# A change to a kernel

A Trainium2 kernel in Tile. Each change is traced through the code before it is run; then its result is given, and at the end why.

## The inputs

From the reference program:

~~~python
D_MODEL = 1024
BATCH = 1
SEQ = 128
DEPTH = 1
DEC_BATCH = 1
DEC_SEQ = 1024
PAST_LEN = 128
GRID_W = 64
N_DIR = 2
RWKV_HEADS = 8
RWKV_HEAD_DIM = 64
RWKV_WIDTH = RWKV_HEADS * RWKV_HEAD_DIM
DECAY_LORA = 64
ICLR_LORA = 64
GATE_LORA = 128
MLSTM_HEADS = 4
MLSTM_HEAD_DIM = 128
MLSTM_WIDTH = MLSTM_HEADS * MLSTM_HEAD_DIM
MLSTM_CHUNK = 64
D_FF = 2816
RMS_EPS = 1e-6
RWKV_GN_EPS = 64e-5
MLSTM_GN_EPS = 1e-5
DECAY_SCALE = 0.606531
RWKV_COLS = 3 * RWKV_WIDTH + N_DIR * DECAY_LORA + N_DIR * ICLR_LORA + GATE_LORA
MLSTM_COLS = 4 * MLSTM_WIDTH + 2 * N_DIR * MLSTM_HEADS
GATE_COLS = 2 * D_MODEL
IN_COLS = RWKV_COLS + MLSTM_COLS + GATE_COLS
kernel_name = 'bidir_rwkv7_mlstm_prefix_dit_step'
_first_inputs = setup_inputs
_narrow_inputs = setup_inputs
~~~

The reference program's inputs, by name, type and shape:

~~~text
x_prompt: float32 [1, 128, 1024]
x_sample: float32 [1, 1024, 1024]
c: float32 [1, 1024]
state_rwkv: float32 [1, 1, 2, 8, 64, 64]
state_mlstm_C: float32 [1, 1, 2, 4, 128, 128]
state_mlstm_n: float32 [1, 1, 2, 4, 128]
state_mlstm_m: float32 [1, 1, 2, 4]
c_ctx: float32 [1024]
ada_w: float32 [1, 1024, 6144]
ada_b: float32 [1, 6144]
norm_g: float32 [1, 4, 1024]
w_in: float32 [1, 1024, 6032]
rwkv_mu: float32 [1, 1920]
rwkv_w0: float32 [1, 2, 512]
rwkv_w_up: float32 [1, 2, 64, 512]
rwkv_a0: float32 [1, 2, 512]
rwkv_a_up: float32 [1, 2, 64, 512]
rwkv_g_up: float32 [1, 128, 512]
rwkv_kk_scale: float32 [1, 512]
rwkv_k_a: float32 [1, 512]
rwkv_r_k: float32 [1, 8, 64]
rwkv_lnx_g: float32 [1, 512]
rwkv_lnx_b: float32 [1, 512]
mlstm_conv: float32 [1, 3, 3, 1024]
mlstm_gate_b: float32 [1, 2, 2, 4]
mlstm_gn_g: float32 [1, 512]
w_branch_rwkv: float32 [1, 512, 1024]
w_branch_mlstm: float32 [1, 512, 1024]
w_out: float32 [1, 1024, 1024]
ffn_up: float32 [1, 1024, 5632]
ffn_conv: float32 [1, 3, 3, 2816]
ffn_conv_b: float32 [1, 2816]
ffn_down: float32 [1, 2816, 1024]
~~~

## The kernel

This version passes the check below. Parts that the changes do not touch are left out, as marked.

~~~python
from contextlib import ExitStack
import numpy as np
import concourse.bass as bass
import concourse.tile as tile
from concourse import mybir
F32 = mybir.dt.float32
F32R = mybir.dt.float32r
AF = mybir.ActivationFunctionType
ALU = mybir.AluOpType
PSUM = bass.MemoryType.PSUM
DRAM = bass.MemoryType.DRAM
T = 1152
NB = 9
G3 = 384
D = 1024
LC = 64
# ... lines 17 to 21 left out
PARAM_ROWS = [
    ("ada_b", 48), ("norm_g", 32), ("rwkv_mu", 15), None, ("rwkv_w0", 8), ("rwkv_a0", 8), ("rwkv_kk_scale", 4),
    ("rwkv_k_a", 4), ("rwkv_r_k", 4), ("rwkv_lnx_g", 4), ("rwkv_lnx_b", 4), ("mlstm_gn_g", 4), ("mlstm_conv", 72),
    ("ffn_conv", 198), ("ffn_conv_b", 22),
]
def conv_taps(v, raw, acc, w):
    img = raw[:, 128:T].rearrange("p (r c) -> p r c", c=64)
    out = acc[:, 128:T].rearrange("p (r c) -> p r c", c=64)
    for i in (-1, 0, 1):
        for j in (-1, 0, 1):
# ... lines 32 to 38 left out
            if i == 0:
                o = acc[:, max(0, -j):128 - max(0, j)]
                v.scalar_tensor_tensor(o, raw[:, max(0, j):128 - max(0, -j)], wt, o, op0=ALU.mult, op1=ALU.add)
# ... lines 42 to 44 left out
def _body(tc, ctx, A, O, dbg, stop):
    nc = tc.nc
    class Ordered:
        def __init__(self, eng):
            self.eng, self.on = eng, False
        def __getattr__(self, name):
            f = getattr(self.eng, name)
            return (lambda *a, **k: tc.keep_in_program_order(f(*a, **k))) if self.on else f
    v, s, gp, pe, sy = (Ordered(e) for e in (nc.vector, nc.scalar, nc.gpsimd, nc.tensor, nc.sync))
    pdma, adma, wdma = gp.dma_start, s.dma_start, s.dma_start
    def dma(*a):
        return sy.dma_start(*a)
    def pinned(it):
        for e in (v, s, gp, sy):
            e.on = True
        next(it)
        for e in (v, s, gp, sy):
            e.on = False
    dpool = ctx.enter_context(tc.tile_pool(name="dram", bufs=1, space=DRAM))
    def dram(name, shape):
        if name in dbg:
            return dbg[name]
        return dpool.tile(list(shape), F32, name=name)
    def pool(name, bufs, stack=None):
        return (stack or ctx).enter_context(tc.tile_pool(name=name, bufs=bufs))
# ... lines 70 to 73 left out
    def banks(**kw):
        pst[0].close()
        pst[0] = ExitStack()
        for nm, n in kw.items():
            rings[nm] = pst[0].enter_context(tc.tile_pool(name=nm, bufs=n, space=PSUM))
    def psg(shape, name="pg"):
        return rings["pg"].tile(shape, F32, tag="pg", name=name)
    def pss(shape, name="ps"):
        return rings["ps"].tile(shape, F32, tag="ps", name=name)
    def psf(shape, name="pf"):
        return rings["pf"].tile(shape, F32, tag="pf", name=name)
    ctx.callback(lambda: pst[0].close())
    banks(pg=3, ps=5)
    def xrows(b):
        return A["x_prompt"][0] if b == 0 else A["x_sample"][0][128 * (b - 1):128 * b]
    KRd = dram("KRd", [2, NCH, 4, 128, 128])
    BKd = dram("BKd", [2, NCH, 4, 128, 128])
    Vd = dram("Vd", [2, T, 4, 64])
    Ad = dram("Ad", [2, 288, 1024])
    Xtd = dram("Xtd", [2, 288, 1024])
    Xnd = dram("Xnd", [2, 288, 1024])
    bond = dram("bond", [4, 128, T])
    sgdd = dram("sgdd", [128, T])
    yrd = dram("yrd", [4, 128, T])
    qkd = dram("qkd", [NB, 128, 8, 128])
    vmd = dram("vmd", [NB, 128, 4, 128])
    sod = dram("sod", [NB, 128, 4, 128])
# ... lines 101 to 107 stand in the diff
    x1d = dram("x1d", [NB, 128, D])
    grd = dram("grd", [2, 2, D])
    wp = pool("wp", 2)
    zsc = ExitStack()
    zst = [pool("zst", 3, zsc)]
    st0 = ExitStack()
# ... lines 114 to 120 left out
    def load_x(b):
        xt = xp.tile([128, D], F32, name="xt", tag="xt", bufs=NB)
        dma(xt, xrows(b))
        xts.append(xt)
    ident = cst.tile([128, 128], F32, name="ident")
    gp.memset(ident, 0.0)
    gp.affine_select(ident, ident, pattern=[[-1, 128]], compare_op=ALU.not_equal, fill=1.0, base=0,
                     channel_multiplier=1)
    sel = cst.tile([128, 2], F32, name="sel")
    gp.memset(sel, 0.0)
    for j in range(4):
        gp.affine_select(sel, sel, pattern=[[-1, 2]], compare_op=ALU.not_equal, fill=1.0, base=-32 * j,
                         channel_multiplier=1)
    eps6 = cst.tile([128, 1], F32, name="eps6")
    gp.memset(eps6, 1e-6)
    mhalf = cst.tile([128, 8], F32, name="mhalf")
    gp.memset(mhalf, -0.5)
# ... lines 138 to 140 left out
    def load_params(b0, b1, dma_, row):
        rows = {b: row[:, 128 * (b - b0):128 * (b - b0) + 128] for b in range(b0, b1)}
        gp.memset(row[:, 0:128 * (b1 - b0)], 0.0)
        pos = 0
        for item in PARAM_ROWS:
            if item is None:
# ... lines 147 to 151 left out
            src = ap.rearrange(f"{ax} -> ({ax})").rearrange("(b p) -> b p", p=128)
            off[nm] = pos
            done = 0
            while done < n:
                b, r = divmod(pos, 128)
                m = min(n - done, 128 - r)
                if b0 <= b < b1:
                    dma_(rows[b][r:r + m, :], src[done:done + m])
                done += m
# ... lines 161 to 166 left out
    load_params(0, 1, pdma, prow.tile([128, 128], F32, name="prow"))
    prow2 = prow.tile([128, 384], F32, name="prow2")
    def P(nm, i=0, n=1):
        return par[:, off[nm] + i:off[nm] + i + n]
    ones = cst.tile([128, 128], F32, name="ones")
    gp.memset(ones, 1.0)
    blk = cst.tile([128, 128], F32, name="blk")
    gp.memset(blk, 0.0)
    gp.memset(blk[0:64, 0:64], 1.0)
    gp.memset(blk[64:128, 64:128], 1.0)
    msk = cst.tile([128, 2, 128], F32, name="msk")
    gp.memset(msk, 1.0)
    for h in range(2):
        r = slice(64 * h, 64 * h + 64)
        for d in range(2):
            for inc in range(2):
                sgn = 1 if d == 0 else -1
                gp.affine_select(msk[r, d, 64 * inc:64 * inc + 64], msk[r, d, 64 * inc:64 * inc + 64],
                                 pattern=[[sgn, 64]], compare_op=ALU.is_ge, fill=0.0,
# ... lines 186 to 192 left out
    def mod_cols(c0, n, na, aw_, rowpool, ps_):
        rows = []
        for c in range(c0, c0 + n, 512):
# ... lines 196 to 206 left out
            rows.append(row)
# ... lines 208 to 212 left out
        v.tensor_tensor(modT[:, b0:b0 + nb, :], pt,
                        P("ada_b", b0, nb).unsqueeze(2).to_broadcast([128, nb, 2]), op=ALU.add)
    def ng(i):
        return P("norm_g", 8 * i, 8).unsqueeze(2).to_broadcast([128, 8, 2])
    def make_scale(name, blk0, i, plus):
        t_ = cst.tile([128, 8, 2], F32, name=name)
        v.scalar_tensor_tensor(t_, modT[:, blk0:blk0 + 8, :], plus, ng(i), op0=ALU.add, op1=ALU.mult)
        return t_
    def rows_out(i, src):
        for c in range(2):
            dma(grd[i, c].rearrange("(k p) -> p k", p=128), src[:, :, c])
    def rows_in(i, tiles):
        for c, t_ in enumerate(tiles):
            dma(t_, grd[i, c:c + 1, :].to_broadcast([128, D]))
# ... lines 227 to 241 left out
    def mods1b(f, row):
# ... lines 243 to 245 left out
        v.tensor_tensor(modT[:, f:f + 9:8, :], pt, par[:, off["ada_b"] + f:off["ada_b"] + f + 9:8].unsqueeze(2)
                        .to_broadcast([128, 2, 2]), op=ALU.add)
        v.scalar_tensor_tensor(sc1[:, f, :], modT[:, 8 + f, :], 1.0, P("norm_g", f).to_broadcast([128, 2]),
                               op0=ALU.add, op1=ALU.mult)
    def rstd_of(src, dst, eps, n):
        s.activation(dst, src, AF.Sqrt, bias=eps[:src.shape[0]], scale=1.0 / n)
        v.reciprocal(dst, dst)
    ssx = crp.tile([128, NB], F32, name="ssx")
    def norm_x(g):
        g3 = slice(3 * g, 3 * g + 3)
        for b in range(3 * g, 3 * g + 3):
            sq = xp.tile([128, D], F32, name="sq", tag="sq", bufs=2)
            if g == 1:
                v.scalar_tensor_tensor(sq, xts[b], 1.0, xts[b], op0=ALU.mult, op1=ALU.mult,
                                       accum_out=ssx[:, b:b + 1])
            else:
                s.activation(sq, xts[b], AF.Square, accum_out=ssx[:, b:b + 1])
# ... lines 263 to 265 left out
    def mod_x(g, fs=range(8)):
        for f in fs:
# ... lines 268 to 273 left out
            for a, b, c in ((0, 1, 0), (1, 3, 1)) if g == 0 else ((0, 3, 1),):
# ... lines 275 to 277 left out
                else:
                    s.activation(hf[:, a:b], pt[:, a:b], AF.Identity, scale=sc1[:, f, c:c + 1],
                                 bias=sh1[:, f, c:c + 1])
            hf = hf.rearrange("p a b -> p (a b)")
            hi, lo = (AS[g][:, i, f] for i in range(2))
            if dve:
                s.activation(hi, hf, AF.Copy)
            else:
                v.tensor_copy(hi, hf)
            (gp if f in (2, 5) else v).tensor_tensor(lo, hf, hi.bitcast(F32), op=ALU.subtract)
# ... lines 288 to 299 stand in the diff
        else:
            hi = pool_.tile([128, nk, ncol], F32R, name="whi", tag=tag + "hi", bufs=bufs)
            lo = pool_.tile([128, nk, ncol], F32R, name="wlo", tag=tag + "lo", bufs=bufs)
# ... lines 303 to 308 stand in the diff
    def mm_split(out, wt, at, nk):
        i, last = 0, 3 * nk - 1
        for (hw, ha) in PARTS:
            for k in range(nk):
                pe.matmul(out, wt(hw, k), at(ha, k), start=(i == 0), stop=(i == last))
                i += 1
    def gemm_part(w2, g, evac, ncol=128, nk=8, ps_=None):
        pt = (ps_ or psg)([128, G3])
        mm_split(pt[:ncol], lambda h, k: w2[h][:, k, :], lambda h, k: AS[g][:, h, k, :], nk)
        evac(g, pt)
    def gemm_block(src, evac, nk=8, ncol=128, ps_=None):
        w2 = split_w([kp(src)], nk, ncol)
        for g in range(3):
            gemm_part(w2, g, evac, ncol, nk, ps_)
    w_in = A["w_in"][0]
# ... lines 324 to 326 left out
    v.tensor_scalar(hmu, P("rwkv_mu", 0, 15), 0.5, None, op0=ALU.mult)
    v.tensor_scalar(omu, P("rwkv_mu", 0, 15), -1.0, 1.0, op0=ALU.mult, op1=ALU.add)
    oka = cst.tile([128, 4], F32, name="oka")
    SEG = ((0, 128), (128, T))
    def zr_evac(i, raw, dst):
        def evac(g, pt):
            s.activation(raw[:, G3 * g:G3 * g + G3], pt, AF.Copy)
            s.activation(dst[:, G3 * g:G3 * g + G3], pt, AF.Identity, scale=omu[:, i:i + 1])
        return evac
    def zr_shift(i, raw, dst):
        for a, b in SEG:
            v.scalar_tensor_tensor(dst[:, a + 1:b], raw[:, a:b - 1], hmu[:, i:i + 1], dst[:, a + 1:b],
                                   op0=ALU.mult, op1=ALU.add)
            v.scalar_tensor_tensor(dst[:, a:b - 1], raw[:, a + 1:b], hmu[:, i:i + 1], dst[:, a:b - 1],
                                   op0=ALU.mult, op1=ALU.add)
    def zr_block(i, dst):
        raw = stage()
        gemm_block(w_in[:, 128 * i:128 * i + 128], zr_evac(i, raw, dst))
        zr_shift(i, raw, dst)
# ... lines 346 to 348 left out
    rws = [xp.tile([128, T], F32, name=f"raw{i}") for i in (12, 13)]
    twd, zad = stage(), stage()
    first = [(split_w([kp(w_in[:, 128 * i:128 * i + 128])], 8, 128), zr_evac(i, raw, x))
             for i, raw, x in zip((12, 13), rws, (twd, zad))]
    rows.append(mods1(1))
    norm_x(0)
    pts = [psg([128, G3]) for _ in first]
    for f in range(9):
# ... lines 357 to 363 left out
        if f < 6:
            rows.append(mods1(f + 2))
# ... lines 366 to 368 left out
        if f == 2:
            for b in range(6, NB):
# ... lines 371 to 373 left out
        for (w2, _), pt in zip(first, pts):
            for i, (hw, ha) in enumerate(PARTS):
                pe.matmul(pt, w2[hw][:, f - 1, :], AS[0][:, ha, f - 1, :], start=(f == 1 and i == 0),
                          stop=(f == 8 and i == 2))
    for (_, ev), pt in zip(first, pts):
        ev(0, pt)
    for g in range(1, 3):
        mod_x(g)
        for w2, ev in first:
            gemm_part(w2, g, ev)
    load_params(1, 4, pdma, prow2)
    for i, raw, x in zip((12, 13), rws, (twd, zad)):
        zr_shift(i, raw, x)
# ... lines 387 to 399 left out
    gp.memset(rst, 1.0)
    gp.memset(rst[:, :, 0:1], 0.0)
    def stack(x, name):
        xs = []
        for d in range(2):
# ... lines 405 to 408 left out
            xs.append(xd)
        return xs
    v.tensor_scalar(oka, P("rwkv_k_a", 0, 4), -1.0, 1.0, op0=ALU.mult, op1=ALU.add)
# ... lines 412 to 414 left out
    sgd = stage()
# ... lines 416 to 418 left out
    def solve(r, d, e, spare=None):
        NI = 96
        q = slice(NI * r, NI * r + NI)
        edma = pdma if e is gp else dma
        Lf = sp.tile([NI, 1024], F32, name="La", tag="L", bufs=3)
        Xf = sp.tile([NI, 1024], F32, name="Lb", tag="L", bufs=3) if spare is None else spare[:NI, :1024]
# ... lines 425 to 430 left out
        for j in range(31) if d == 0 else range(31, 0, -1):
# ... lines 432 to 434 left out
            e.tensor_tensor(t3, L[:, j, i].unsqueeze(2).to_broadcast([NI, n, m]),
                            X[:, j:j + 1, c].to_broadcast([NI, n, m]), op=ALU.mult)
# ... lines 437 to 455 left out
    def zm_o(f):
        so = stage()
# ... lines 458 to 474 left out
    def zm_qk(f):
        raw = stage()
# ... lines 477 to 490 left out
    FILL = [[(zm_o, 0), (zm_qk, 0), (zm_gates, 0), (zm_qk, 1)],
# ... lines 492 to 495 left out
    for p in range(4):
        pc = slice(128 * p, 128 * p + 128)
        wraw = stage()[:, 0:512]
        wup = [pp.tile([128, 4, 128], F32R, name=f"wup{i}", tag=f"wup{i}") for i in range(2)]
        for i, nm in enumerate(("rwkv_w_up", "rwkv_a_up")):
# ... lines 501 to 513 left out
        sq = pp.tile([128, T], F32, name="sqk", tag="zmisc")
        s.activation(sq, kt, AF.Square, scale=P("rwkv_kk_scale", p))
        for g in range(3):
            gs = slice(G3 * g, G3 * g + G3)
            pt = pss([128, G3], "ptss")
            pe.matmul(pt, blk, sq[:, gs], start=True, stop=True)
            v.tensor_scalar(kk[:, gs], pt, 1e-24, None, op0=ALU.max)
        s.activation(kk, kk, AF.Ln)
        s.activation(kk, kk, AF.Exp, scale=-0.5)
        v.scalar_tensor_tensor(kk, kt, P("rwkv_kk_scale", p), kk, op0=ALU.mult, op1=ALU.mult)
        kds = pp.tile([128, T], F32, name="kds", tag="kds")
        rf = rst.rearrange("p c t -> p (c t)")
        for d in range(2):
            Am = pp.tile([128, NCH, LC], F32, name="Am", tag="zmisc")
            cs_ = pp.tile([128, T], F32, name="cs", tag="cs")
            at_ = pp.tile([128, T], F32, name="at", tag="at")
            for g in range(3):
# ... lines 531 to 534 left out
                s.activation(cs_[:, gs], pt, AF.Sigmoid, bias=P("rwkv_w0", 4 * d + p))
# ... lines 536 to 538 left out
                s.activation(at_[:, gs], pt, AF.Sigmoid, bias=P("rwkv_a0", 4 * d + p))
            for g in range(3):
# ... lines 541 to 551 left out
                s.activation(KR[:, :, 1, :], cs, AF.Exp, scale=-DECAY)
                s.activation(cs, cs, AF.Exp, scale=DECAY)
                e0 = LC - 1 if d == 0 else 0
                f0 = 0 if d == 0 else LC - 1
                for n, c, st in wl_pos(d, g):
                    v.tensor_copy(WL[:, n, d, p:p + 1] if st is None else WL[:, n, d, p:p + 1][:, ::st],
# ... lines 558 to 565 left out
                v.tensor_scalar(kx, at, P("rwkv_k_a", p), oka[:, p:p + 1], op0=ALU.mult, op1=ALU.add)
# ... lines 567 to 590 left out
            elif p > 0:
                solve(p - 1, d, gp)
            if d == 0:
                fill = iter(FILL[p])
                fn, f = next(fill)
                fn(f)
        vst = pp.tile([128, NB, 128], F32, name="vst", tag="zmisc")
# ... lines 598 to 605 left out
        v.scalar_tensor_tensor(kds, rt, P("rwkv_r_k", p), kds, op0=ALU.mult, op1=ALU.mult)
# ... lines 607 to 609 left out
            pe.matmul(pt, blk, kds[:, gs], start=True, stop=True)
            v.tensor_tensor(vt[:, gs], pt, vt[:, gs], op=ALU.mult)
        dma(bond[p], vt)
        for fn, f in fill:
            fn(f)
    stp.close()
# ... lines 616 to 631 stand in the diff
                    pe.matmul(pt, w2s[f][hw][:, k, :], AS[g][:, ha, k, :], start=(n == 0), stop=(n == 23))
                    if n == 11:
                        yield
                s.activation(sg[:, G3 * g:G3 * g + G3], pt, AF.Tanh, scale=0.5)
                if g == 2:
                    adma(sgz[f], sg)
                yield
# ... lines 639 to 645 stand in the diff
    yhp = pool("yh", 1, mpc)
    ysum = yhp.tile([128, NCH, 4, 64], F32, name="ysum", tag="yh")
    mk = pool("mk", 1, mpc)
# ... lines 649 to 654 stand in the diff
    ABs = [[ysp.tile([128, 4, 2, LC], F32, name=f"AB{d}{i}") for i in range(2)] for d in range(2)]
    for d in range(2):
        for i in range(2):
            v.memset(TTs[d][i], 0.0)
            for h in range(2):
                gp.memset(ABs[d][i][64 - 64 * h:128 - 64 * h, :, h, :], 0.0)
    cp = pool("scan", 2, cpc)
# ... lines 662 to 664 left out
    def new_suv(n):
        suv = cp.tile([128, 2, 2, 2, 4, LC], F32, name="suv", tag="suv", bufs=2)
        for d in range(2):
            c = ORDER[n][d]
            for h in range(2):
                r = slice(64, 128) if h == 0 else slice(0, 64)
                src = Vd[h, c * LC:c * LC + LC].rearrange("t p n -> t (p n)")
                pdma(suv[r, d, h].rearrange("t x p n -> t x (p n)"),
                     src.unsqueeze(1).to_broadcast([64, 2, 4 * LC]))
# ... lines 674 to 679 left out
    def init_state(st, suv):
        if st is None:
            for h in range(2):
                gp.memset(suv[64 * h:64 * h + 64, :, h, 0], 0.0)
# ... lines 684 to 688 left out
        for h in range(2):
            hr = slice(64 * h, 64 * h + 64)
            v.tensor_copy(suv[hr, :, h, 0], pt[hr])
    class Front:
        pass
# ... lines 694 to 700 stand in the diff
        q.BK = cp.tile([128, 4, 128], F32, name="BKs", tag="BKs")
        dma(q.BK, BKd[d, c].rearrange("p k n -> k p n"))
        q.TT = TTs[d][n % 2]
        q.AB = ABs[d][n % 2]
        q.XN = cp.tile([128, 4, 32], F32, name="XN", tag="XN", bufs=4)
# ... lines 706 to 708 left out
        for h in range(2):
# ... lines 710 to 712 left out
            pdma(q.XN[64 * h + f0:64 * h + f0 + 32], xn[:, c, h, d].rearrange("p s t -> s p t"))
        return q
    def scores(n, d, q):
        f0 = 32 * d
        f1 = 32 - f0
        sc_ = [psf([128, 4, 128], f"psc{h}") for h in range(2)]
        for p, h, hr in HP:
            pe.matmul(sc_[h][:, p, :], q.BK[hr, p, :], q.KA[hr, p, h, :], start=True, stop=True)
        pt = psf([128, 4, 128], "pbk")
        for p in range(4):
            pe.transpose(pt[:, p, :], q.BK[:, p, :], ident)
        q.A0 = cp.tile([128, 4, 32], F32, name="A0", tag="A0")
        for h in range(2):
            hr = slice(64 * h, 64 * h + 64)
            orr = slice(64 - 64 * h, 128 - 64 * h)
            a0 = 64 * h + f0
            s.activation(q.A0[a0:a0 + 32], sc_[h][a0:a0 + 32, :, f1:f1 + 32], AF.Copy)
            v.tensor_tensor(q.KA[orr, :, h, :], sc_[h][orr], msk[orr, d:d + 1, :].to_broadcast([64, 4, 128]),
                            op=ALU.mult)
            v.tensor_tensor(q.AB[hr, :, h, :], sc_[h][hr, :, 64:128],
                            msk[hr, d:d + 1, 64:128].to_broadcast([64, 4, 64]), op=ALU.mult)
        q.BT = cp.tile([128, 4, 128], F32, name="BT", tag="BT", bufs=3)
        s.activation(q.BT, pt, AF.Copy)
    def merge(qs):
        HT = cp.tile([128, 4, 32], F32, name="HT", tag="HT")
        pt = psf([128, 4, 32], "pmh")
        for d, q in enumerate(qs):
# ... lines 740 to 744 left out
        yield
        pt = psf([128, 4, 32], "pmt")
        for d, q in enumerate(qs):
# ... lines 748 to 752 left out
        for d, q in enumerate(qs):
            f1 = 32 - 32 * d
            for h in range(2):
                a0 = 64 * h + 32 * d
                s.activation(q.TT[a0:a0 + 32, :, h, f1:f1 + 32], pt[a0:a0 + 32], AF.Copy, scale=-1.0)
        yield
    def back(n, qs, suv, suv_next, parts):
        pt = pss([128, 2, 4, LC], "pP")
        for d, q in enumerate(qs):
            for p, h, hr in HP:
                pe.matmul(pt[hr, d, p, :], q.KA[:, p, h, 0:64], suv[:, d, h, 0, p, :], start=True, stop=True)
        Pm = cp.tile([128, 2, 4, LC], F32, name="Pm", tag="Pm", bufs=1)
        s.activation(Pm, pt, AF.Copy, scale=-1.0)
        next(parts)
        pt = pss([128, 2, 4, LC], "pU")
        for d, q in enumerate(qs):
# ... lines 769 to 772 left out
        next(parts)
        pn = pss([128, 2, 4, LC], "pN")
        for d, q in enumerate(qs):
            for p, h, hr in HP:
                pe.matmul(pn[hr, d, p, :], q.BT[:, p, 64 * h:64 * h + 64], suv[:, d, h, 1, p, :],
                          start=True, stop=True)
        sn = cp.tile([128, 2, 4, LC], F32, name="sn", tag="sn2", bufs=1)
        for h in range(2):
            hr = slice(64 * h, 64 * h + 64)
# ... lines 782 to 787 stand in the diff
                pe.matmul(py[hr, d, p, :], q.KA[:, p, h, 64:128], suv[:, d, h, 0, p, :], start=True, stop=False)
                pe.matmul(py[hr, d, p, :], q.AB[:, p, h, :], suv[:, d, h, 1, p, :], start=False, stop=True)
        for d in range(2):
            c = ORDER[n][d]
            if c not in seen:
# ... lines 793 to 796 left out
        next(parts)
        return sn
    def finish_ctx(sn):
        pt = pss([128, 2, 4, 64], "pfs")
        for d in range(2):
            for p, h, hr in HP:
                pe.matmul(pt[hr, d, p, :], sn[hr, d, p, :], ident[hr, hr], start=True, stop=True)
        so = rp.tile([128, 2, 4, 64], F32, name="so", tag="yt")
        v.tensor_copy(so, pt)
        for d in range(2):
            dma(O["s_rwkv"][0, 0, d].rearrange("(p h) i j -> (h i) p j", h=2), so[:, d])
    gup = rp.tile([128, 512], F32, name="gup", bufs=1)
    dma(gup, A["rwkv_g_up"][0])
    def rpost(b):
        bs = slice(128 * b, 128 * b + 128)
        y = ysum[:, 2 * b:2 * b + 2].rearrange("t c p n -> t (c p) n")
        sgd = rp.tile([128, 128], F32, name="sgd2", tag="sgd2", bufs=2)
        dma(sgd, sgdd[:, bs])
        mu = rp.tile([128, 8], F32, name="ymu", tag="ymu", bufs=2)
        v.tensor_reduce(mu, y, axis=mybir.AxisListType.X, op=ALU.add)
        v.tensor_scalar(mu, mu, -1.0 / 64, None, op0=ALU.mult)
# ... lines 818 to 833 stand in the diff
        pt = psf([128, 4, 128], "pgt")
        for c in range(2):
            for p in range(4):
                for h in range(2):
# ... lines 838 to 848 stand in the diff
    def gates():
        gi = mg.tile([128, 128], F32, name="gi")
        gf = mg.tile([128, 128], F32, name="gf")
        gp.memset(gi, 0.0)
        gp.memset(gf, 0.0)
        for d in range(2):
            for t_, o in ((gi, 0), (gf, 8)):
                dma(t_[64 * d:64 * d + 36], gtd[o + 4 * d:o + 4 * d + 4].rearrange("h (c t) -> (h c) t", t=128))
        yield
        bb = mg.tile([128, 128], F32, name="bb")
        v.scalar_tensor_tensor(bb, gf, -1.0, gf, op0=ALU.mult, op1=ALU.max)
        s.activation(bb, bb, AF.Exp, scale=-1.0)
        s.activation(bb, bb, AF.Ln, bias=ones[:, 0:1])
# ... lines 862 to 864 left out
        GG = mg.tile([128, 128], F32, name="GG")
# ... lines 866 to 876 left out
        yield
        rrs, m0s = [], []
        for d in range(2):
            rr = mg.tile([4, NB, 2], F32, name=f"rr{d}")
            dma(rr, red[d].rearrange("(h c) x -> h c x", c=NB))
            rrs.append(rr)
            m0 = mg.tile([4, 1], F32, name=f"m0{d}")
            dma(m0, A["state_mlstm_m"][0, 0, d].unsqueeze(1))
            m0s.append(m0)
        yield
        for d, (rr, m0) in enumerate(zip(rrs, m0s)):
            mm = mg.tile([4, NB + 2], F32, name=f"mm{d}")
            mpv = mg.tile([4, NB], F32, name=f"mpv{d}")
            v.tensor_scalar(mm[:, 0:1], rr[:, 0, 1:2], 0.0, rr[:, 0, 0:1], op0=ALU.max, op1=ALU.add)
            dma(O["s_m"][0, 0, d].unsqueeze(1), mm[:, 0:1])
            gp.memset(mpv[:, 0:1], 0.0)
# ... lines 893 to 902 left out
        gp.memset(mc, 0.0)
        for d in range(2):
            dma(mc[64 * d:64 * d + 36], mpd[d].rearrange("h c -> (h c)").unsqueeze(1))
        yield
        mx = mg.tile([128, 1], F32, name="mx")
        v.tensor_tensor(mx, mc, bG[:, 1:2], op=ALU.max)
        Ms = GG
        v.tensor_scalar(Ms, GG, mc, None, op0=ALU.max)
        em = bb
        v.tensor_tensor(em, bb, Ms, op=ALU.add)
        s.activation(em, em, AF.Exp, scale=-1.0)
        LSC = -0.5 * float(np.log(128.0))
        mcs = mg.tile([128, 1], F32, name="mcs")
        v.tensor_scalar(mcs, mc, LSC, None, op0=ALU.add)
        it = lf
        s.activation(it, Ms, AF.Exp, scale=-1.0, bias=mcs)
        dc = mg.tile([128, 1], F32, name="dc")
        v.tensor_tensor(dc, mc, mx, op=ALU.subtract)
# ... lines 921 to 928 stand in the diff
            pt = psf([128, 128], "pgt")
            pe.transpose(pt, t_, ident)
            if i == 0:
                v.tensor_scalar(o, pt, LSC, None, op0=ALU.add)
                v.tensor_scalar(gg, gg, mx, None, op0=ALU.subtract)
                s.activation(gg, gg, AF.Exp)
            else:
# ... lines 936 to 958 stand in the diff
    zq = zg_groups(list(range(NZ0, 16)))
    st0 = state_load()
    fr = {n: [loads(n, d) for d in range(2)] for n in range(2)}
    for d in range(2):
        scores(0, d, fr[0][d])
    for _ in merge(fr[0]):
# ... lines 965 to 988 stand in the diff
        return
    mp = pool("ms", 2, mpc)
    mf = pool("mf", 2, mpc)
    mbig = mf.tile([128, 2, 128], F32, name="mbig", bufs=1)
    gp.memset(mbig, 0.0)
    for d in range(2):
        sgn = 1 if d == 0 else -1
        gp.affine_select(mbig[:, d], mbig[:, d], pattern=[[sgn, 128]], compare_op=ALU.is_ge, fill=BIG,
                         base=0, channel_multiplier=-sgn)
    if stop == "yr":
        mpc.close()
        return
    banks(pg=2, ps=2, pf=2)
    h0 = mp.tile([128, 4, 128], F32, name="h0", tag="h0", bufs=1)
    hsum = []
    seen, Ss = set(), {}
    def hs_of(c):
        if c == 0:
            return h0
        if not hsum:
            hsum.append(yhp.tile([128, NB - 1, 4, 128], F32, name="hsum", tag="yh"))
        return hsum[0][:, c - 1]
    def pair(name):
        return pss([128, 2, 512], name)[:, :, 0:260].rearrange("p q (j n) -> p q j n", n=130)
    def cols(t_, d, c):
# ... lines 1014 to 1041 stand in the diff
                pe.matmul(pp_[:, h, :], q.qk[:, 4 + h, :], q.qk[:, h, :], start=True, stop=True)
            Ss[c] = mp.tile([128, 4, 128], F32, name="S", tag="S", bufs=8)
            s.activation(Ss[c], pp_, AF.Copy)
        pk = psf([128, 4, 128], "pmk")
        for h in range(4):
            pe.transpose(pk[:, h, :], q.qk[:, 4 + h, :], ident)
# ... lines 1048 to 1053 stand in the diff
        d, c = q.d, q.c
        CN2 = mp.tile([128, 4, 130], F32, name="CN", tag=f"CN{d}")
        gp.tensor_tensor(CN2[:, :, 0:129], CN[:, :, 0:129],
                         decb[:, 36 * d:36 * d + 36].rearrange("p (h c) -> p h c", c=NB)[:, :, c]
                         .unsqueeze(2).to_broadcast([128, 4, 129]), op=ALU.mult)
        pn = pair("pmN")
        for h in range(4):
            o = pn[:, h // 2, h % 2, 0:129]
            pe.matmul(o, q.MI[:, 0, h, :], q.vx[:, h, 0:129], start=True, stop=False)
            pe.matmul(o, q.MI[:, 1, h, :], CN[:, h, 0:129], start=False, stop=True)
        pc = pair("pmC")
        for h in range(4):
            pe.matmul(pc[:, h // 2, h % 2, 0:129], q.kw[:, h, :], q.vx[:, h, 0:129], start=True, stop=True)
        den = mp.tile([128, 2, 2], F32, name="den", tag="den")
        dn = pn[:, :, :, 128]
        v.tensor_tensor(den, dn, cols(gT[1], d, c).rearrange("p (q j) -> p q j", j=2), op=ALU.max)
# ... lines 1070 to 1072 left out
        if c not in seen:
            for h in range(4):
                s.activation(hs[:, h // 2, h % 2, :], pn[:, h // 2, h % 2, 0:128], AF.Copy,
                             scale=den[:, h // 2, h % 2:h % 2 + 1])
# ... lines 1077 to 1081 left out
                                       op0=ALU.mult, op1=ALU.add)
        C4 = CN2.rearrange("p (q j) n -> p q j n", j=2)[:, :, :, 0:129]
        v.tensor_tensor(C4, pc[:, :, :, 0:129], C4, op=ALU.add)
        return CN2
    def mfinish(c):
        h3 = hs_of(c)
# ... lines 1088 to 1103 stand in the diff
            pe.transpose(pt[:, h, :], h3[:, h, :], ident)
# ... lines 1105 to 1110 stand in the diff
        CN = mp.tile([128, 4, 130], F32, name="CN", tag=f"CN{d}")
        if cn is None:
            gp.memset(CN, 0.0)
            return CN
        pt = psf([128, 4, 128], "pmi")
        for h in range(4):
# ... lines 1117 to 1122 left out
    def state_loads(d):
        cn = mf.tile([128, 4, 128], F32, name="cn0", tag="sqm")
        adma(cn, A["state_mlstm_C"][0, 0, d].rearrange("h v k -> v h k"))
        nr = mf.tile([4, 128], F32, name="nr0", tag="nr0")
        adma(nr, A["state_mlstm_n"][0, 0, d])
        return cn, nr
    def state_out(d, CN):
# ... lines 1130 to 1132 left out
        co = mf.tile([128, 4, 128], F32, name="co", tag="sqm")
        v.tensor_copy(co, pt)
        dma(O["s_C"][0, 0, d].rearrange("h v k -> v h k"), co)
        pt = psf([4, 128], "pmo2")
        pe.transpose(pt, CN[:, :, 128], ident)
        no = mf.tile([4, 128], F32, name="no", tag="nr0")
        v.tensor_copy(no, pt)
        dma(O["s_n"][0, 0, d], no)
# ... lines 1141 to 1157 stand in the diff
        done = c in seen
        CNs[d] = mback(qs[i], CNs[d])
# ... lines 1160 to 1187 stand in the diff
    mpc.close()
    zsc.close()
    zst[0] = pool("zst3", 3, zsc)
    with tc.tile_pool(name="br", bufs=1) as bp, tc.tile_pool(name="brl", bufs=2) as bl:
        ys = [bp.tile([128, 2, 4, T], F32R, name="y2" + nm) for nm in "mr"][::-1]
        def load_y(y2, src, dma_):
            for k in range(4):
                dma_(y2[:, 1, k].bitcast(F32), src[k])
                s.activation(y2[:, 0, k], y2[:, 1, k].bitcast(F32), AF.Copy)
                v.tensor_tensor(y2[:, 1, k], y2[:, 1, k].bitcast(F32), y2[:, 0, k].bitcast(F32), op=ALU.subtract)
        load_y(ys[0], yrd, pdma)
        fill(80)
        load_y(ys[1], ymd, dma)
        banks(pg=5, ps=3)
        wb = (A["w_branch_rwkv"][0], A["w_branch_mlstm"][0])
        for f in range(8):
            w2 = split_w([kp(w[:, 128 * f:128 * f + 128]) for w in wb], 8, 128)
            mod_cols(128 * (16 + 3 * f), 384, 128,
                     lambda: stage()[:, 0:D].rearrange("p (k n) -> p k n", k=8), bl, pss)
            sgs = []
            for i in range(2):
                t_ = bl.tile([128, T], F32, name=f"sg{i}", tag="sg", bufs=3)
                dma(t_, sgz[8 * i + f])
                sgs.append(t_)
            for g in range(3):
# ... lines 1213 to 1218 left out
                gp.tensor_tensor(m, m, sgs[1][:, gs], op=ALU.add)
                s.activation(AS[g][:, 0, f, :], m, AF.Copy, scale=0.5)
# ... lines 1221 to 1232 left out
    def modulate(pool, xh, b, scale, shift, AS):
        g, o = divmod(b, 3)
        c = 0 if b == 0 else 1
        for q in range(2):
# ... lines 1237 to 1241 left out
            for j in range(4):
                f = 4 * q + j
                if b == NB - 1 and j % 2:
                    s.activation(hf[:, j, :], pt[:, j, :], AF.Identity, scale=scale[:, f, c:c + 1],
                                 bias=shift[:, f, c:c + 1])
                else:
                    v.tensor_scalar(hf[:, j, :], pt[:, j, :], scale[:, f, c:c + 1], shift[:, f, c:c + 1],
# ... lines 1249 to 1252 left out
            (v if b == NB - 1 else gp).tensor_tensor(lo, hf, hi.bitcast(F32), op=ALU.subtract)
    with tc.tile_pool(name="wo", bufs=1) as wop, tc.tile_pool(name="wot", bufs=2) as wt:
        gr = rows_in(0, [wop.tile([128, D], F32, name=f"grow{c}") for c in range(2)])
        wo2 = [split_w([A["w_out"][0][128 * k:128 * k + 128].unsqueeze(1)], 1, D, wop, f"wo{k}", 1) for k in range(8)]
        def wo_mm(pts, blocks):
            for k in range(8):
                for b in blocks:
                    g, o = divmod(b, 3)
                    for q in range(2):
                        for i, (ha, hw) in enumerate(((0, 0), (0, 1), (1, 0))):
# ... lines 1263 to 1265 left out
        for blocks in ((0, 1),) + tuple((b,) for b in range(2, NB)):
            pts = {b: [psg([128, 512], "pwo") for q in range(2)] for b in blocks}
            wo_mm(pts, blocks)
            for b in blocks:
# ... lines 1270 to 1274 left out
                for q in range(2):
                    pt = pts[b][q]
                    s.activation(ob[:, 512 * q:512 * q + 512], pt, AF.Square, accum_out=ss[:, q:q + 1])
# ... lines 1278 to 1284 left out
                s.activation(ob, xt, AF.Square, accum_out=s2)
# ... lines 1286 to 1297 left out
    with tc.tile_pool(name="fa", bufs=1) as fa:
        acc = fa.tile([128, NB, D], F32, name="facc")
        with tc.tile_pool(name="ff", bufs=NG + 1) as fp, tc.tile_pool(name="fc", bufs=1) as fc, \
                tc.tile_pool(name="wd", bufs=NG + 1) as wdp:
            uas = {}
            def up_act(i):
                raw = fc.tile([128, T], F32, name="uraw", tag="uraw")
                ua = fc.tile([128, T], F32, name="ua", tag="ua")
                def evac(g, pt):
                    gs = slice(G3 * g, G3 * g + G3)
                    s.activation(raw[:, gs], pt, AF.Copy)
                    s.activation(ua[:, gs], pt, AF.Identity, scale=P("ffn_conv", 22 * 4 + i),
                                 bias=P("ffn_conv_b", i))
                gemm_block(up[:, 128 * i:128 * i + 128], evac)
                conv_taps(v, raw, ua, lambda t: P("ffn_conv", 22 * t + i))
# ... lines 1313 to 1324 left out
            def out_norm(b):
                sq = fc.tile([128, D], F32, name="sq3", tag="uraw")
# ... lines 1327 to 1330 left out
                else:
                    for q in range(2):
                        qs = slice(512 * q, 512 * q + 512)
# ... lines 1334 to 1338 left out
            def out_sum(b, rs):
                x, y = x3[b // 3][:, b % 3, :], x3[b // 3][:, 3 + b % 3, :]
                out = O["y_prompt"][0] if b == 0 else O["y_sample"][0][128 * (b - 1):128 * b]
                for q in range(2):
                    qs = slice(512 * q, 512 * q + 512)
# ... lines 1344 to 1350 left out
            for r, idx in enumerate(ROUNDS):
                fs, wds = [], []
# ... lines 1353 to 1369 left out
                for b in range(NB):
                    bs = slice(128 * b, 128 * b + 128)
                    for q in range(2):
                        qs = slice(512 * q, 512 * q + 512)
# ... lines 1374 to 1397 left out
def kernel(**inputs):
# ... lines 1399 to 1402 left out
    for name in _INS:
        a = np.ascontiguousarray(inputs[name])
        arrays[f"in_{name}"] = a
        A[name] = nc.dram_tensor(f"in_{name}", a.shape, mybir.dt.from_np(a.dtype), kind="ExternalInput").ap()
# ... lines 1407 to 1411 left out
~~~

## The check

Each version is built for the chip and then run in the instruction-level simulator with its race detector on. The run must end, and the outputs must be finite and agree with the reference within bounds. A version can fail by a data race, a semaphore race, a deadlock, NaN or inf, wrong values, a read of memory that it has not written, or a refusal by the build. The simulator fills memory that was never written with NaN and refuses most reads of bytes that still belong to an earlier tile. Tile gives a tile its slot at its first write; tiles of one tag take their slots in the order in which the code first writes them, while other ready work may be reordered; a deadlock over slots is found when the kernel is built.

## Change 1, to the kernel above

~~~diff
--- before.py
+++ after.py
@@ -101,7 +101,7 @@
     gtd = dram("gtd", [16, T])
     red = dram("red", [2, 36, 2])
     mpd = dram("mpd", [2, 4, NB])
-    Mrd = dram("Mrd", [2, 2, 36, 128])
+    Mrd = dram("Mrd", [2, NB, 2, 4, 128])
     dcd = dram("dcd", [2, 36])
     ymd = dram("ymd", [4, 128, T])
     sgz = dram("sgz", [16, 128, T])
@@ -288,12 +288,14 @@
     def stage():
         return zst[0].tile([128, T], F32, name="zraw", tag="zraw")
     nsplit = [0]
-    def split_w(srcs, nk, ncol, pool_=None, tag="w", bufs=2):
+    def load_w(srcs, nk, ncol):
         raw = wp.tile([128, nk, ncol], F32, name="wraw", tag="wlo", bufs=4)
         n = nk // len(srcs)
         for i, src in enumerate(srcs):
             (dma if nsplit[0] < 3 else wdma)(raw[:, n * i:n * i + n], src)
         nsplit[0] += 1
+        return raw
+    def split_raw(raw, nk, ncol, pool_=None, tag="w", bufs=2):
         if pool_ is None:
             hi = wp.tile([128, nk, ncol], F32R, name="whi", tag="whi", bufs=2)
             lo = wp.tile([128, nk, ncol], F32R, name="wlo", tag="wlo", bufs=4)
@@ -303,6 +305,8 @@
         s.activation(hi, raw, AF.Copy)
         v.tensor_tensor(lo, raw, hi.bitcast(F32), op=ALU.subtract)
         return hi, lo
+    def split_w(srcs, nk, ncol, *a):
+        return split_raw(load_w(srcs, nk, ncol), nk, ncol, *a)
     def kp(src):
         return src.rearrange("(k p) n -> p k n", p=128)
     PARTS = ((0, 0), (0, 1), (1, 0))
@@ -616,16 +620,21 @@
     if stop in ("prep", "sol"):
         return
     def zg_groups(fs):
-        w2s = {}
+        w2s, raws = {}, {}
         def load(f):
-            w2s[f] = split_w([kp(w_in[:, 3984 + 128 * f:4112 + 128 * f])], 8, 128)
+            raws[f] = load_w([kp(w_in[:, 3984 + 128 * f:4112 + 128 * f])], 8, 128)
+        def split(f):
+            w2s[f] = split_raw(raws.pop(f), 8, 128)
         for i, f in enumerate(fs):
             if f not in w2s:
                 load(f)
+                split(f)
             sg = stage()
             for g in range(3):
-                if g == 1 and i + 1 < len(fs):
+                if g == 0 and i + 1 < len(fs):
                     load(fs[i + 1])
+                if g == 2 and i + 1 < len(fs):
+                    split(fs[i + 1])
                 pt = psg([128, G3])
                 ops = [(h, k) for h in PARTS for k in range(8)]
                 for n, ((hw, ha), k) in enumerate(ops):
@@ -639,7 +648,7 @@
     def fill(n):
         for _ in range(n):
             next(zq, None)
-    banks(pg=2, ps=3, pf=3)
+    banks(pg=1, ps=3, pf=4)
     zsc.close()
     zst[0] = pool("zst2", 2, zsc)
     mpc = ExitStack()
@@ -649,6 +658,7 @@
     gT = [mk.tile([128, 128], F32, name=f"gT{i}") for i in range(3)]
     decb = mk.tile([128, 72], F32, name="decb")
     rp = pool("rpost", 1, mpc)
+    hp = pool("hp", 4, mpc)
     cpc = ExitStack()
     ysp = pool("ysp", 1, cpc)
     TTs = [[ysp.tile([128, 4, 2, LC], F32, name=f"TT{d}{i}") for i in range(2)] for d in range(2)]
@@ -694,7 +704,7 @@
     def loads(n, d):
         c = ORDER[n][d]
         q = Front()
-        q.KA = cp.tile([128, 4, 2, 128], F32, name="KA", tag="KA", bufs=4)
+        q.KA = hp.tile([128, 4, 2, 128], F32, name="KA", tag="KA")
         for h in range(2):
             hr = slice(64 * h, 64 * h + 64)
             dma(q.KA[hr, :, h, :], KRd[d, c, :, hr].rearrange("p k n -> k p n"))
@@ -782,6 +792,7 @@
             v.tensor_tensor(sn[hr], pn[hr], suv[hr, :, h, 0], op=ALU.add)
             wl = WL[hr, n].unsqueeze(3).to_broadcast([64, 2, 4, LC])
             v.tensor_tensor(sn[hr] if suv_next is None else suv_next[hr, :, h, 0], sn[hr], wl, op=ALU.mult)
+        next(parts)
         py = pss([128, 2, 4, LC], "pY")
         for d, q in enumerate(qs):
             for p, h, hr in HP:
@@ -818,16 +829,16 @@
         v.tensor_tensor(y, y, mu.unsqueeze(2).to_broadcast([128, 8, 64]), op=ALU.add)
         sq = rp.tile([128, 8, 64], F32, name="sqy", tag="bon")
         s.activation(sq, y, AF.Square)
+        yield
         va = rp.tile([128, 8], F32, name="yva", tag="yva", bufs=2)
         v.tensor_reduce(va, sq, axis=mybir.AxisListType.X, op=ALU.add)
         v.tensor_scalar(va, va, 1.0 / 64, 64e-5, op0=ALU.mult, op1=ALU.add)
         gp.tensor_tensor(va, va, mhalf, op=ALU.pow)
-        v.tensor_tensor(y, y, va.unsqueeze(2).to_broadcast([128, 8, 64]), op=ALU.mult)
-        yield
         bon = rp.tile([128, 4, 128], F32, name="bon", tag="bon")
         pdma(bon, bond[:, :, bs].rearrange("p c t -> c p t"))
-        for p in range(4):
-            s.activation(bon[:, p, :], bon[:, p, :], AF.Identity, bias=P("rwkv_lnx_b", p))
+        yield
+        v.tensor_tensor(y, y, va.unsqueeze(2).to_broadcast([128, 8, 64]), op=ALU.mult)
+        yield
         pgg = psf([128, 4, 128], "pgg")
         for p in range(4):
             pe.matmul(pgg[:, p, :], gup[:, 128 * p:128 * p + 128], sgd, start=True, stop=True)
@@ -838,11 +849,14 @@
                     hr = slice(64 * h, 64 * h + 64)
                     pe.matmul(pt[hr, p, 64 * c:64 * c + 64], y[hr, 4 * c + p, :], ident[hr, hr],
                               start=True, stop=True)
+        for p in range(4):
+            s.activation(bon[:, p, :], bon[:, p, :], AF.Identity, bias=P("rwkv_lnx_b", p))
         yt = rp.tile([128, 4, 128], F32, name="yt", tag="yt")
         for p in range(4):
             v.scalar_tensor_tensor(yt[:, p, :], pt[:, p, :], P("rwkv_lnx_g", p), bon[:, p, :], op0=ALU.mult,
                                    op1=ALU.add)
         v.tensor_tensor(yt, pgg, yt, op=ALU.mult)
+        yield
         pdma(yrd[:, :, bs].rearrange("p c t -> c p t"), yt)
         yield
     mg = pool("mg", 1, cpc)
@@ -921,8 +935,9 @@
         s.activation(dc, dc, AF.Exp)
         for d in range(2):
             r = slice(64 * d, 64 * d + 36)
-            dma(Mrd[0, d], Ms[r])
-            dma(Mrd[1, d], it[r])
+            for x, t_ in enumerate((Ms, it)):
+                for h in range(4):
+                    dma(Mrd[d, :, x, h], t_[64 * d + NB * h:64 * d + NB * h + NB])
             dma(dcd[d].unsqueeze(1), dc[r])
         yield
         for i, (t_, o) in enumerate(zip((gg, em, gg), gT)):
@@ -936,23 +951,40 @@
                 v.tensor_copy(o, pt)
         dma(decb, dcd.rearrange("d r -> (d r)").unsqueeze(0).to_broadcast([128, 72]))
         yield
+    def slot():
+        while late:
+            next(late.pop())
+        if due:
+            r = due[0]
+            next(r)
+            left[0] -= 1
+            if left[0] == 0:
+                late.append(due.pop(0))
+                left[0] = 4
     def between(n):
         if n + 1 == len(ORDER):
-            for i in range(3):
-                if due:
-                    due.pop(0)()
-                fill(2)
+            for i in range(4):
+                slot()
+                if i != 2:
+                    fill(2)
                 yield
             return
         qs = fr[n + 1]
-        for d in range(2):
-            scores(n + 1, d, qs[d])
-            yield
+        scores(n + 1, 0, qs[0])
+        slot()
+        yield
+        scores(n + 1, 1, qs[1])
+        slot()
+        fill(1)
+        yield
         m = merge(qs)
         next(m)
-        if due:
-            due.pop(0)()
-        fill(2)
+        slot()
+        yield
+        if n == 2:
+            finish_ctx(ctx_sn[0])
+        slot()
+        fill(1)
         next(m)
         yield
     POST = {1: 0, 11: 4, 12: 5, 13: 3, 14: 6, 15: 2, 16: 7}
@@ -965,24 +997,36 @@
         pass
     suv = new_suv(0)
     init_state(None, suv)
-    gate, due = gates(), []
-    pe.on = True
+    gate, due, late, left, ctx_sn = gates(), [], [], [4], []
+    rest = (pe, v, s, gp, sy)
+    for e in rest:
+        e.on = True
+    first_m = []
     for n in range(len(ORDER)):
         nxt = None if n + 1 == len(ORDER) else new_suv(n + 1)
         if n == 1:
             init_state(st0, nxt)
         if n > 0 and n + 1 < len(ORDER):
             fr[n + 1] = [loads(n + 1, d) for d in range(2)]
+        if nxt is None:
+            qk0 = stage()[:, 0:1024].rearrange("p (a t) -> p a t", t=128)
+            dma(qk0, qkd[0])
+            for d in range(2):
+                MI = hp.tile([128, 2, 4, 128], F32, name="MI", tag="KA")
+                dma(MI, Mrd[d, 0].unsqueeze(0).to_broadcast([128, 2, 4, 128]))
+                first_m.append((qk0, MI))
         sn = back(n, fr.pop(n), suv, None if n == 1 else nxt, between(n))
         suv = nxt
         if n == 1:
-            due.append(lambda sn=sn: finish_ctx(sn))
+            ctx_sn.append(sn)
         if n in POST:
-            r = rpost(POST[n])
-            next(r)
-            due.append(lambda r=r: next(r))
+            due.append(rpost(POST[n]))
         if n in (3, 4, 5, 6, 8, 10):
-            pinned(gate)
+            next(gate)
+    for r in late:
+        next(r)
+    for e in rest[1:]:
+        e.on = False
     cpc.close()
     if stop == "scan":
         mpc.close()
@@ -1014,28 +1058,28 @@
         return t_[:, 64 * d:64 * d + 36].rearrange("p (h c) -> p h c", c=NB)[:, :, c]
     class Chunk:
         pass
-    def mload(d, c):
+    def mload(d, c, first=None):
         q = Chunk()
-        q.d, q.c, q.vx = d, c, None
+        q.d, q.c = d, c
+        q.vx = None
+        if first is not None:
+            q.qk, q.MI = first
+            return q
         q.qk = mp.tile([128, 8, 128], F32, name="qk", tag="qk", bufs=3)
         dma(q.qk, qkd[c])
-        q.MI = mp.tile([128, 2, 4, 128], F32, name="MI", tag="MI", bufs=4)
-        for x in range(2):
-            src = Mrd[x, d].rearrange("(h c) t -> h c t", c=NB)[:, c, :]
-            dma(q.MI[:, x], src.unsqueeze(0).to_broadcast([128, 4, 128]))
+        q.MI = hp.tile([128, 2, 4, 128], F32, name="MI", tag="KA")
+        dma(q.MI, Mrd[d, c].unsqueeze(0).to_broadcast([128, 2, 4, 128]))
         return q
-    def values(q, dma_):
-        q.vx = mp.tile([128, 4, 130], F32, name="vx", tag="vx", bufs=2)
-        dma_(q.vx[:, :, 0:128], vmd[q.c])
-        gp.memset(q.vx[:, :, 128:129], 1.0)
     def mfront(q):
         d, c = q.d, q.c
         dm, qi = q.MI[:, 0], q.MI[:, 1]
-        if q.vx is None:
-            values(q, dma)
+        if (d, c) == (1, 0):
+            q.vx = qs[0].vx
+        else:
+            q.vx = mp.tile([128, 4, 130], F32, name="vx", tag="vx", bufs=2)
+            dma(q.vx[:, :, 0:128], vmd[c])
+            gp.memset(q.vx[:, :, 128:129], 1.0)
         gp.tensor_tensor(dm, dm, mbig[:, d:d + 1, :].to_broadcast([128, 4, 128]), op=ALU.add)
-        for h in range(4):
-            s.activation(dm[:, h, :], dm[:, h, :], AF.Exp, scale=-1.0, bias=cols(gT[0], d, c)[:, h:h + 1])
         if c not in Ss:
             pp_ = psf([128, 4, 128], "pmP")
             for h in range(4):
@@ -1048,6 +1092,8 @@
         q.kw = mp.tile([128, 4, 128], F32, name="kw", tag="kw", bufs=2)
         for h in range(4):
             s.activation(q.kw[:, h, :], pk[:, h, :], AF.Copy, scale=cols(gT[2], d, c)[:, h:h + 1])
+        for h in range(4):
+            s.activation(dm[:, h, :], dm[:, h, :], AF.Exp, scale=-1.0, bias=cols(gT[0], d, c)[:, h:h + 1])
         v.tensor_tensor(dm, Ss[c], dm, op=ALU.mult)
         gp.tensor_tensor(qi, q.qk[:, 0:4, :], qi, op=ALU.mult)
     def mback(q, CN):
@@ -1088,16 +1134,18 @@
         mu = mf.tile([128, 4], F32, name="mu", tag="mu")
         v.tensor_reduce(mu, h3, axis=mybir.AxisListType.X, op=ALU.add)
         v.tensor_scalar(mu, mu, -1.0 / 128, None, op0=ALU.mult)
-        sq = mf.tile([128, 4, 128], F32, name="sqm", tag="sqm")
+        sq = mf.tile([128, 128], F32, name="sqm", tag="sqj", bufs=1)
         va = mf.tile([128, 4], F32, name="va", tag="va")
         for h in range(4):
-            s.activation(sq[:, h, :], h3[:, h, :], AF.Square, bias=mu[:, h:h + 1], accum_out=va[:, h:h + 1])
+            s.activation(sq, h3[:, h, :], AF.Square, bias=mu[:, h:h + 1], accum_out=va[:, h:h + 1])
+        yield
         v.tensor_scalar(va, va, 1.0 / 128, 1e-5, op0=ALU.mult, op1=ALU.add)
         gp.tensor_tensor(va, va, mhalf[:, 0:4], op=ALU.pow)
+        so = mf.tile([128, 4, 128], F32, name="som", tag="sqm")
+        dma(so, sod[c])
+        yield
         for h in range(4):
             v.tensor_scalar(h3[:, h, :], h3[:, h, :], mu[:, h:h + 1], va[:, h:h + 1], op0=ALU.add, op1=ALU.mult)
-        so = mf.tile([128, 4, 128], F32, name="som", tag="sqm")
-        dma(so, sod[c])
         yield
         pt = psf([128, 4, 128], "pmf")
         for h in range(4):
@@ -1105,6 +1153,7 @@
         for h in range(4):
             v.scalar_tensor_tensor(so[:, h, :], pt[:, h, :], P("mlstm_gn_g", h), so[:, h, :],
                                    op0=ALU.mult, op1=ALU.mult)
+        yield
         dma(ymd[:, :, 128 * c:128 * c + 128].rearrange("h p t -> p h t"), so)
         yield
     def state(d, cn=None, nr=None):
@@ -1141,17 +1190,19 @@
     MORD = [(0, 0)] + [(1 + i, 8 - i) for i in range(8)]
     SEQ = [(d, cc[d]) for cc in MORD for d in range(2)]
     CNs = [state(d) for d in range(2)]
-    qs = [mload(*dc) for dc in SEQ[0:3]]
-    for q in qs[0:2]:
-        values(q, pdma)
+    qs = [mload(*dc, first=x) for dc, x in zip(SEQ[0:2], first_m)]
+    for e in rest[1:]:
+        e.on = True
     sts = [state_loads(d) for d in range(2)]
+    qs.append(mload(*SEQ[2]))
     rps = [rpost(b) for b in (1, 8)]
+    mfront(qs[0])
     next(rps[0])
-    for q in qs[0:2]:
-        mfront(q)
-    next(rps[1])
+    mfront(qs[1])
+    next(rps[0])
     fill(2)
-    fins, half = [], []
+    next(rps[0])
+    old, new, stores = [], [], []
     for i, (d, c) in enumerate(SEQ):
         if i + 3 < len(SEQ):
             qs.append(mload(*SEQ[i + 3]))
@@ -1160,28 +1211,43 @@
         if i < 2:
             next(rps[i])
             sts[d] = state(d, *sts[d])
-        for m in half:
-            next(m)
-        half = fins[0:1]
-        del fins[0:1]
-        for m in half:
+        if i == 0:
+            next(rps[0])
+            next(rps[1])
+        for m in stores + old + new:
             next(m)
         if i + 2 < len(SEQ):
             mfront(qs[i + 2])
+        if i == 0:
+            next(rps[1])
+        for m in new:
+            next(m)
         fill(1)
-        if done:
-            fins.append(mfinish(c))
+        for m in old:
+            next(m)
+        stores, old, new = old, new, [mfinish(c)] if done else []
+        if i == 0:
+            next(rps[1])
         if i == 1:
+            next(rps[1])
             for e in range(2):
                 state_out(e, CNs[e])
             CNs = sts
-    for m in half:
+    for m in stores + old + new:
         next(m)
-    for m in fins:
+    for m in new:
         next(m)
-        fill(2)
+    fill(1)
+    for m in old:
         next(m)
-    pe.on = False
+        next(m)
+    for m in new:
+        next(m)
+        fill(1)
+        next(m)
+        next(m)
+    for e in rest:
+        e.on = False
     if stop == "ym":
         mpc.close()
         return
~~~

### Trace

1. Hunks in order.
- `Mrd` becomes `[2, NB, 2, 4, 128]` (DRAM).
- `split_w` splits into `load_w` and `split_raw`; rings `wlo` (4), `whi` (2).
- `zg_groups` loads the next weights at g 0 and splits them at g 2.
- Scan banks become pg 1, ps 3, pf 4.
- New pool `hp` (4) takes tag `KA` out of `cp`.
- `back` gains one `next(parts)`.
- `rpost` is cut into more segments; tags `bon`, `yt`.
- `gates` writes `Mrd` per head.
- New `slot`, new `between`; `finish_ctx` runs at n 2.
- All engines are kept in program order; `qk0` and two `MI` tiles are loaded at the last step.
- `mload`, `mfront`, `mfinish` and the mLSTM loop are rescheduled; `sqj` is a new tag, and `vx` is shared.

2. `Mrd` layout. Source rows are `64*d + NB*h + c`, because gates were loaded as `"h (c t) -> (h c) t"`. `dma(Mrd[d, :, x, h], t_[64 * d + NB * h:64 * d + NB * h + NB])` moves [9,128] to [9,128]; h = 3 ends at row 36. The reader `Mrd[d, c].unsqueeze(0).to_broadcast([128, 2, 4, 128])` obtains x 0 = Ms and x 1 = it for all four heads, matching `q.MI[:, 0], q.MI[:, 1]`. Closed by these indices.

3. Are there as many generator steps as calls in the scan? `back` calls `next(parts)` after Pm, U, sn and pY: four. `between` for n < 17 yields after scores 0, scores 1, first merge step and end: four; its last branch yields four. `gates` has six yields, and six n values advance it; the `Mrd` writes come at n 8, before the n 17 read. Counts agree.

4. `rpost` yields after Square, after the bon load, after the y multiply, after yt and after the store: five. `slot` gives four, then `late` gives the fifth. A block appended at n 1 takes all four slots of n 2; the ones from 11 to 16 each use the following n. The block from n 16 ends in n 17, and `for r in late: next(r)` stores it. No two blocks are interleaved, so `bon` with one buffer holds sq (read in segment 2), then bon (read in segment 4), then the next sq. Closed by `due.pop(0)` only when `left[0] == 0`.

5. Does `finish_ctx` read a `sn` whose only slot has been taken? `sn` uses `tag="sn2", bufs=1`. At n 2 the new sn is first written after the second `next(parts)`, while `finish_ctx(ctx_sn[0])` is emitted in the fourth. So the Vector write of sn(2) waits for the TensorE matmuls of `pfs`. Now that Vector is also in program order, a cycle would need TensorE to wait for a Vector instruction behind that write.
TensorE work ahead of pfs: pP, scores(3), pU, the zg matmuls of `fill(1)`, pN, the first merge matmuls, pY. scores(3) is masked earlier on Vector. pY reads KA, AB and suv, not sn. Slots of ps run pP, pU, pN, pY, pfs over three banks: pY needs pP, pfs needs pU, and both are evacuated before pN. rpost segment 3 at part 3 has no matmul. The second merge matmuls come after pfs. So pfs can run, sn(1) is released, and sn(2) follows.

6. The merge evacuation of HT lies in lines left out. A Vector evacuation between the two directions' matmuls in the one bank would matter to step 5; one after both would not. Nothing printed shows the former. The old placement was likewise after sn(2), but Vector was then free to reorder, so this stays a small residual risk.

7. PSUM with pg 1: zg's `pt` stays open between an odd and an even fill. Each n does `fill(1)` in part 2 and `fill(1)` in part 4, so it is closed at each n boundary, including the `init_state` call. Between the two only pss and psf are used. pf 4 covers psc0, psc1 and pbk, then pmh, or pgg with pgt. After n 17: 34 + 6 = 40 fills, even, so `banks(pg=2, ps=2, pf=2)` interrupts no accumulation. Total 1 + 3 + 4 = 8 banks, and later 2 + 4 + 2 = 8.

8. Weight rings: first writes in `wlo` run raw0, lo0, raw1, lo1, raw2, lo2. raw2 takes raw0's slot, read by split 0. lo2, at g 2 of group 1, finds raw1's slot free after split 1, and lo0's after all group 0 matmuls. hi2 takes hi0's, free after those matmuls. Printed callers pass `split_w` positional arguments. Closes.

9. Stage ring with two slots: can qk0 block an sg in a cycle? At 34 fills group 5 is at its fourth step and holds sg5. qk0 takes sg4's slot, which was stored at fill 30. Fills 35–40 finish sg5 and start sg6, in sg5's slot. `fill(2)` to 42 finishes sg6. sg7, if there is one, is first written at fill 44 in qk0's slot. qk0's reads are all in `mfront(qs[0])` and `mfront(qs[1])`, emitted before fill 41. No cycle. Its 1024 columns view as `[128, 8, 128]`, as `qkd[0]` is. The end of the mLSTM part has 40 + 2 + 18 + 1 + 1 = 62 fills; the old count is 62 too.

10. `hp` ring: at n 17 KA(17) holds two slots; MI 0 and 1 take KA(16)'s, whose last readers are in back(16). MI 2 and 3 take KA(17)'s after the scan. Later MI(i+3) takes MI(i-1), read last in mback(i-1). KA and MI are both 4096 bytes per partition. `hp` belongs to `mpc`, so `cpc.close()` leaves it. Space: KA leaves `cp` and MI leaves `mp`, so growth is sqj's 512 bytes.

11. `q.vx = qs[0].vx` for (1, 0): `mfront(qs[0])` runs first, and `qs` is the chunk list then; its later `slice` use comes afterwards. vx has two slots: vx0, vx(2), then vx(3) in mfront at i 1, after mback(1) read vx0. The ones column was written by `gp.memset`. Written before read.

12. rps: block 1 gets segments 1, 2 and 3 before the loop, then 4 and 5 at i 0. Block 8 then starts: segments 1, 2 and 3 at i 0, 4 and 5 at i 1. Block 1's bon is read in segment 4, before block 8's sq. `hsum` shares ysum's slot and is first written at i 2, after block 8's transposing matmuls at i 1. Closes.

13. `mfinish` has five yields. A generator made at k gets 1 and 2 at k+1, 3 and 4 at k+2, 5 at k+3. som(k+2) is loaded after som(k) is stored, so `sqm` with two slots suffices. cn0 tiles are read at i 0 and 1 by `state`, co tiles stored at i 1, and the first som comes at i 2. The tail gives stores one step, old three and new five. `sqj` is written four times by ScalarE and never read; only `accum_out` counts.

14. Moving the dm Exp after kw keeps it before `v.tensor_tensor(dm, Ss[c], dm, ...)`. New operands are DMA between DRAM and SBUF or ScalarE on SBUF; none puts GpSimd or DMA on PSUM, which the Trainium skill's PSUM page forbids.

15. No printed line fails. The riskiest access is `finish_ctx` reading sn(1) after sn(2)'s first write in a one-slot ring under full program order; the pY and pfs matmuls, which read nothing from sn(2), close it. The forecast is a pass, with a slot deadlock as the remaining doubt.

Verdict before the run: it passes the check (chance of passing: 80 in 100).

### Result

The version passed the check. It also gave the right result on a Trainium2 chip.

## Why change 1 passed

A near version deadlocked:

~~~text
DeadlockException: Deadlock detected!
Tile som_12254 (needed by I-12255, InstDMACopy from kernel.py::52) is waiting for a slot of tag 'sqm' of pool 'mf' (bufs=2); all of that tag's slots are held by som_12149, som_12218.
Tile whi_12789 (needed by I-12791, InstActivation from kernel.py::305) is waiting for a slot of tag 'whi' (without tag= or offset=, a tile's tag is its name) of pool 'wp' (bufs=2); all of that tag's slots are held by whi_12505, whi_12647.
[cut]
~~~

From that version to this one:

~~~diff
--- before.py
+++ after.py
@@ -1234,12 +1234,11 @@
                 state_out(e, CNs[e])
             CNs = sts
+    for m in stores + old + new:
+        next(m)
     for m in new:
         next(m)
-        next(m)
+    fill(1)
     for m in old:
         next(m)
-        fill(1)
-        next(m)
-    for m in stores + old:
         next(m)
     for m in new:
~~~

The easiest place to break was the `sqm` ring at the mLSTM tail. It has two slots, while three `mfinish` generators are alive: `stores` with its tile awaiting the store, `old` with its tile loaded, and `new` not yet started. `new`'s second segment is `dma(so, sod[c])`, which needs the `stores` tile's slot.

The near version advanced `new` twice before `for m in stores + old:`. The sync engine is kept in program order there, so the load was queued ahead of `dma(ymd[...], so)`, the only instruction that frees the slot. The message names this: `som_12254`, needed by a DMA copy, waits while `som_12149` and `som_12218` hold `sqm`. The holders are likely the `stores` and `old` tiles. The `whi_12789` wait is likely a follow-on; the message is cut there.

This version opens the tail with `for m in stores + old + new:`. It emits the store first and gives `new` only its Square segment; the next `for m in new:` then loads. The loop body keeps the same order. The rule comes from the message and the code: under program order, the instruction that frees a slot must not stand behind the one waiting for it on the same queue.

The trace in hindsight. The forecast was right. Step 13 decided it: "som(k+2) is loaded after som(k) is stored", with one, three and five tail steps, recounts correctly and is exactly what the near version broke. Step 15 ranked the `sn` reuse above this ring, yet the failure nearby was at `sqm`.

Fills recount to 34, 40 and 62, and `rpost` to five segments.

Step 5 rested on the left-out `pU` evacuation, step 6 on left-out merge lines, and step 3 on no yield hiding in the left-out parts of `gates`. The pass settles step 6's deadlock doubt for this build. The correct chip run is separate evidence for the hardware.

To carry over. When a generator pipeline is re-cut on engines kept in program order, check its drain as well as its loop: for each ring, the last use that frees a slot must not stand behind the load that reuses it on the same queue.
